# A change to a kernel

A Trainium2 kernel in Tile. Each change is traced through the code before it is run; then its result is given, and at the end why.

## The inputs

From the reference program:

~~~python
D_MODEL = 2048
BATCH = 1
SEQ = 128
DEPTH = 1
DEC_BATCH = 1
DEC_SEQ = 256
PAST_LEN = 128
GRID_W = 64
WA = 512
WB = 512
N_POOL_GROUPS = 4
POOL_GC = WB // N_POOL_GROUPS
POOL_WINDOWS = (2, 4, 8, 16)
WC = 1024
N_HEADS = 4
HEAD_DIM = WC // N_HEADS
CONV_A_WIDTH = 31
FFN_CONV_WIDTH = 3
D_FF = 5632
CHUNK = 64
N_BRANCH = 3
N_MOD = 6
EPS = 1e-6
FORGET_BIAS = 3.0
OFF_GLU = 0
OFF_POOL = OFF_GLU + 2 * WA
OFF_QKV = OFF_POOL + WB
OFF_OG = OFF_QKV + 3 * WC
OFF_GATES = OFF_OG + WC
OFF_MERGE = OFF_GATES + 4 * N_HEADS
N_IN = OFF_MERGE + N_BRANCH * D_MODEL
kernel_name = 'hybrid_diffusion_conv_pool_mlstm_step'
~~~

The reference program's inputs, by name, type and shape:

~~~text
x_prompt: float32 [1, 128, 2048]
x_sample: float32 [1, 256, 2048]
state_C: float32 [1, 1, 2, 4, 256, 256]
state_n: float32 [1, 1, 2, 4, 256]
state_m: float32 [1, 1, 2, 4]
c: float32 [1, 2048]
c_ctx: float32 [2048]
w_ada: float32 [1, 2048, 12288]
b_ada: float32 [1, 12288]
norm_mix_pre: float32 [1, 2048]
norm_mix_post: float32 [1, 2048]
norm_ffn_pre: float32 [1, 2048]
norm_ffn_post: float32 [1, 2048]
w_in: float32 [1, 2048, 11792]
b_in: float32 [1, 11792]
conv_a_w: float32 [1, 31, 512]
conv_a_b: float32 [1, 512]
ln_a_w: float32 [1, 512]
ln_a_b: float32 [1, 512]
w_a_out: float32 [1, 512, 2048]
w_pool: float32 [1, 4, 128, 512]
pool_scale: float32 [1, 2048]
mlstm_norm_w: float32 [1, 1024]
w_c_out: float32 [1, 1024, 2048]
w_out: float32 [1, 2048, 2048]
w_ffn_up: float32 [1, 2048, 11264]
ffn_conv_w: float32 [1, 3, 5632]
ffn_conv_b: float32 [1, 5632]
w_ffn_down: float32 [1, 5632, 2048]
~~~

## The kernel

This version passes the check below. Parts that the changes do not touch are left out, as marked.

~~~python
from collections import deque
from contextlib import ExitStack
import ml_dtypes
import numpy as np
import concourse.bacc as bacc
import concourse.bass as bass
import concourse.tile as tile
from concourse import bass_utils, mybir
from concourse._compat import with_exitstack
F32 = mybir.dt.float32
F32R = mybir.dt.float32r
BF16 = mybir.dt.bfloat16
AF = mybir.ActivationFunctionType
ALU = mybir.AluOpType
PSUM = bass.MemoryType.PSUM
P = 128
D = 2048
KD = D // P
SEQ = 128
LAT = 256
NT = SEQ + LAT
HW = NT + 2
GRID_W = 64
ROWS = LAT // GRID_W
WA = 512
WC = 1024
NH = 4
HD = WC // NH
TAPS = 31
HALF = TAPS // 2
DFF = 5632
NF = DFF // P
EPS = 1e-6
NEG = -1.0e30
PIECE = 1024
CBUF = HALF + (SEQ + HALF) + ROWS * (GRID_W + HALF)
# ... lines 37 to 43 stand in the diff
    ("norm_mix_post", KD),
    ("norm_ffn_pre", KD),
    ("norm_ffn_post", KD),
    ("b_in", 93),
    ("conv_a_w", 4 * TAPS),
    ("conv_a_b", 4),
    ("ln_a_w", 4),
    ("ln_a_b", 4),
    ("pool_scale", KD),
    ("mlstm_norm_w", 8),
    ("ffn_conv_w", 3 * NF),
    ("ffn_conv_b", NF),
    ("pool_edge", 26),
# ... lines 57 to 63 left out
T_GLU, T_POOL, T_Q, T_K, T_V, T_OG, T_GATE, T_MERGE = 0, 8, 12, 20, 28, 36, 44, 45
class Piece:
    def __init__(self, src, shape, use, after=None, before=None, vec=None, early=False, onload=None,
                 whole=False):
        self.src = src
        self.shape = shape
        self.use = use
        self.after = after or []
        self.before = before
        self.vec = vec
        self.early = early
        self.onload = onload
        self.whole = whole
@with_exitstack
def body(ctx: ExitStack, tc: tile.TileContext, i, o):
    nc = tc.nc
    ctx.enter_context(tc.manual_schedule())
    act, dve, pe, sync, gp = nc.scalar, nc.vector, nc.tensor, nc.sync, nc.gpsimd
    def open_pool(name, side):
        cm = tc.tile_pool(name=name, bufs=1, side=side, reuse_waits="tile")
# ... lines 84 to 86 left out
    cp = ctx.enter_context(tc.tile_pool(name="const", bufs=1, side="left"))
    wp = ctx.enter_context(tc.tile_pool(name="wp", bufs=1, side="left"))
    hp = ctx.enter_context(tc.tile_pool(name="hp", bufs=1, side="left"))
    psp = ctx.enter_context(tc.tile_pool(name="psp", bufs=1, space=PSUM))
    uid = [0]
    def name(base):
        uid[0] += 1
        return f"{base}{uid[0]}"
    def bank(b, shape=(P, 512)):
        return psp.tile(list(shape), F32, name=name("ps"), tag=f"bank{b}")
    rot = {"acc": 3, "bg": 0}
    def accbank():
        rot["acc"] = (rot["acc"] + 1) % 4
        return bank(rot["acc"])
    def bgbank():
        rot["bg"] = (rot["bg"] + 1) % 4
        return bank(4 + rot["bg"])
    def tmp(tag="t", n=NT, bufs=4, dt=F32):
        return cp.tile([P, n], dt, name=name(tag), tag=tag, bufs=bufs)
    vec = cp.tile([P, NV], F32, name="vec")
    condT = cp.tile([P, KD, 2], F32, name="condT")
    ident = cp.tile([P, P], F32, name="ident")
    identb = cp.tile([P, P], BF16, name="identb")
    pair = cp.tile([4, 2], F32, name="pair")
    ones = cp.tile([P, P], F32, name="ones")
    eps = cp.tile([P, 1], F32, name="eps")
    S1 = cp.tile([P, KD, 2], F32, name="S1")
    H1 = cp.tile([P, KD, 2], F32, name="H1")
    MODR = cp.tile([P, 4, KD, 2, 2], F32, name="MODR")
# ... lines 116 to 122 stand in the diff
    dve.memset(eps, EPS)
    def v(n, c=0, w=1):
        return vec[:, VOFF[n] + c : VOFF[n] + c + w]
    def vb(n, c, w):
        return v(n, c, w).unsqueeze(2).broadcast_to([P, w, 2])
    def split(hi, lo, src):
        act.activation(hi, src, AF.Copy)
        dve.tensor_sub(lo, src, hi.bitcast(F32))
    class Pair:
        def __init__(self, pool, shape, tag, bufs=1):
            self.hi = pool.tile(shape, F32R, name=name(tag + "h"), tag=tag + "h", bufs=bufs)
            self.lo = pool.tile(shape, F32R, name=name(tag + "l"), tag=tag + "l", bufs=bufs)
    def mm3(out, wh, wl, x, xl, first, last):
        pe.matmul(out, wh, x, start=first, stop=False, skip_group_check=True)
        pe.matmul(out, wh, xl, start=False, stop=False, skip_group_check=True)
        pe.matmul(out, wl, x, start=False, stop=last, skip_group_check=True)
    NRAW, NHI, NLO, AHEAD = 4, 3, 3, 2
    ERAW, EHI, EAHEAD = 6, 4, 3
    stream = []
    bgq = [deque(), deque(), deque()]
    def run_stream():
        n = len(stream)
        raws, his, vraws = {}, {}, {}
        free = {True: ERAW, False: NRAW}
        def load(j):
            pc = stream[j]
            if pc.early:
                t = app.tile([P, PIECE], F32, name=name("eraw"), tag="eraw", bufs=ERAW)
            else:
                t = wp.tile([P, PIECE], F32, name=name("raw"), tag="raw", bufs=NRAW)
            f = int(np.prod(pc.shape))
            dst = t[:, :f]
            if len(pc.shape) > 1:
                dst = dst.rearrange("p (a b) -> p a b", a=pc.shape[0])
            if pc.onload is not None:
                pc.onload()
            sync.dma_start(dst, pc.src)
            raws[j] = (t, f)
            free[pc.early] -= 1
        def dosplit(j):
            pc = stream[j]
            t, f = raws.pop(j)
            if pc.whole:
                src = t[:, :f]
                if len(pc.shape) > 1:
                    src = src.rearrange("p (a b) -> p a b", a=pc.shape[0])
                his[j] = (src, None)
                return
            free[pc.early] += 1
# ... lines 172 to 174 left out
            if pc.early:
                hi = app.tile([P, PIECE], F32R, name=name("ehi"), tag="ehi", bufs=EHI)
                lo = app.tile([P, PIECE], F32R, name=name("elo"), tag="elo", bufs=EHI)
            else:
                hi = wp.tile([P, PIECE], F32R, name=name("whi"), tag="whi", bufs=NHI)
                lo = wp.tile([P, PIECE], F32R, name=name("wlo"), tag="wlo", bufs=NLO)
# ... lines 181 to 189 left out
        mmj = [j for j in range(n) if stream[j].vec is None]
        state = {"ld": 0, "sp": 0}
        def load_ahead():
            while state["ld"] < n and free[stream[state["ld"]].early]:
                load(state["ld"])
                state["ld"] += 1
        def split_to(j):
            while state["sp"] < min(j, n):
                dosplit(state["sp"])
                state["sp"] += 1
# ... lines 200 to 202 left out
        for q, j in enumerate(mmj):
            pc = stream[j]
# ... lines 205 to 211 left out
            pc.use(*his.pop(j))
            if pc.whole:
                free[pc.early] += 1
# ... lines 215 to 217 left out
            pend = list(pc.after)
            for b in bgq:
                if b:
                    b.popleft()()
            if len(bgq[2]) > 2:
                bgq[2].popleft()()
# ... lines 224 to 227 left out
    def flush_bg(which=(0, 1, 2)):
        for w in which:
            while bgq[w]:
                bgq[w].popleft()()
# ... lines 232 to 235 left out
    gp.dma_start(ident, i["ident"])
    gp.dma_start(identb, i["identb"])
    gp.dma_start(pair, i["pair"])
    def sqrt_table():
        act.activation(tmp("dm", 1, bufs=1), eps, AF.Sqrt)
# ... lines 241 to 244 left out
    gp.memset(cs4.bitcast(F32), 0.0)
    dve.tensor_mul(cs, condT, sg)
    act.activation(cs4[:, :, 0:2], cs, AF.Copy)
    dve.tensor_sub(cs4[:, :, 2:4], cs, cs4[:, :, 0:2].bitcast(F32))
    R = {}
    def token_sums(ps, ss, first, last):
        for t in range(3):
            pe.matmul(ps[:, 384 + t : 385 + t], ss[:, t * P : (t + 1) * P], ones[:, 0:1], start=first and t == 0,
                      stop=last, skip_group_check=True)
    def token_scale(ps, key):
        c = tmp("rc", 3, bufs=1)
        act.activation(c, ps[:, 384:387], AF.Sqrt, bias=eps, scale=1.0 / D)
        dve.reciprocal(c, c)
        for t in range(3):
            pe.matmul(ps[:, t * P : (t + 1) * P], c[:, t : t + 1].broadcast_to([P, P]), ident, start=t == 0, stop=True,
                      skip_group_check=True)
        r = cp.tile([P, NT], F32, name=name("r"), tag="rscale")
        act.activation(r, ps[:, :NT], AF.Copy)
        R[key] = r
    def rms_scale(ss, key, ps):
        token_sums(ps, ss, True, True)
        token_scale(ps, key)
    def sumsq_tile(ss, src, first):
        if first:
            act.activation(ss, src, AF.Square)
        else:
            t = tmp()
            act.activation(t, src, AF.Square)
            dve.tensor_add(ss, ss, t)
    def rms1_part(k):
        def f():
            if k == 0:
                R["ss1"] = cp.tile([P, NT], F32, name="ss1", tag="ss")
            sumsq_tile(R["ss1"], x1[:, k], k == 0)
        return f
    def rms1_end():
        ps = bank(7)
        pe.matmul(ps[:, :NT], ones, R["ss1"], start=True, stop=True)
        t = tmp()
        act.activation(t, ps[:, :NT], AF.Sqrt, bias=eps, scale=1.0 / D)
# ... lines 285 to 290 stand in the diff
            st["t"] = tmp()
            dve.tensor_mul(st["t"], x1[:, k], R["r1"])
        def p2():
# ... lines 294 to 300 stand in the diff
        def p3():
            dve.tensor_sub(hx[k].lo, st["t"], hx[k].hi.bitcast(F32))
        return p1, p2, p3
    ada = {}
    def ada_use(g, q):
        def f(hi, lo):
            if q == 0:
                ada[g] = bank(4 + g % 2)
            ps = ada[g]
            for a in range(2):
                k = 2 * q + a
                if lo is None:
                    pe.matmul(ps[0:2], cs[:, k], hi[:, a], start=False, stop=k == KD - 1, skip_group_check=True)
                    continue
                pe.matmul(ps, cs4[:, k], hi[:, a], start=k == 0, stop=False, skip_group_check=True)
                pe.matmul(ps, cs4[:, k], lo[:, a], start=False, stop=k == KD - 1, skip_group_check=True)
        return f
    def ada_rows(g):
        def f():
            row = app.tile([4, 512], F32, name=name("row"), tag="row", bufs=2)
            act.activation(row, ada[g][0:4, :], AF.Copy)
            if g < 7:
                bgq[1].append(lambda: None)
            bgq[1].append(lambda: ada_cols(g, row))
        return f
    def ada_cols(g, row):
        ps = bank(6)
        for c in range(4):
            pe.matmul(ps[:, 2 * c : 2 * c + 2], row[:, c * P : (c + 1) * P], pair, start=True, stop=True,
                      skip_group_check=True)
        bgq[1].append(lambda: ada_mod(g, ps))
    def ada_mod(g, ps):
        k = 2 * g
        pv = ps[:, 0:8].rearrange("p (k c) -> p k c", c=2)
        dve.scalar_tensor_tensor(S1[:, k : k + 2], pv[:, 0:2], 1.0, vb("b_ada", KD + k, 2), ALU.add, ALU.add)
        dve.tensor_mul(S1[:, k : k + 2], S1[:, k : k + 2], vb("norm_mix_pre", k, 2))
        dve.tensor_add(H1[:, k : k + 2], pv[:, 2:4], vb("b_ada", k, 2))
# ... lines 338 to 343 left out
        if g < 7:
            bgq[1].extend((a1, both(a2, b1), both(b2, a3), b3))
        else:
            a1()
            b1()
            bgq[1].extend((both(a2, b2), both(a3, b3)))
    bgq[0].append(lambda: None)
    for k in range(0, KD, 3):
        bgq[0].append(lambda k=k: [rms1_part(c)() for c in range(k, min(k + 3, KD))])
    bgq[0].append(rms1_end)
    acc = {}
    EARLY = (T_GATE, T_GLU + 4, T_GLU, T_GLU + 5)
    def early_use(g):
        def f(hi, lo):
            for c, t in enumerate(EARLY):
                if g == 0:
                    acc["z", t] = bank(c)
                w = slice(c * P, (c + 1) * P)
                for a in range(2):
                    k = 2 * g + a
                    mm3(acc["z", t][:, :NT], hi[:, a, w], lo[:, a, w], hx[k].hi, hx[k].lo, k == 0, k == KD - 1)
        return f
    def early_piece(g, **kw):
        return Piece(i["w_in0"][g], (2, 512), early_use(g), **kw)
    def part_use(t, b, k0, k1):
        def f(hi, lo):
            if k0 == 0:
                acc["z", t] = bank(b)
            ps = acc["z", t][:, :NT]
            for k in range(k0, k1):
                mm3(ps, hi[:, k - k0], lo[:, k - k0], hx[k].hi, hx[k].lo, k == 0, k == KD - 1)
        return f
    def part_piece(t, b, k0, k1, **kw):
        return Piece(i["w_in"][t, :, k0:k1], (k1 - k0, P), part_use(t, b, k0, k1), **kw)
    TX, TY = T_GLU + 1, T_GLU + 6
    for g in range(8):
        for q in range(8):
            stream.append(Piece(i["w_ada1"][g, :, 2 * q : 2 * q + 2], (2, 512), ada_use(g, q), early=True,
                                whole=g < 2 and q % 2 == 1,
                                after=[ada_rows(g)] if q == 7 else None,
                                onload=(lambda c=q // 2: load_x(c)) if g == 0 and q % 2 else None))
            if q == 2 and g > 1:
                stream.append(early_piece(g - 2))
# ... lines 387 to 410 left out
    def dense_use(key, part, nparts, x=None):
        def f(hi, lo):
            src = x if x is not None else hx
# ... lines 414 to 421 left out
    def dense(key, src, after, before=None, x=None):
        for part in range(2):
            stream.append(Piece(src[:, 8 * part : 8 * part + 8], (8, P), dense_use(key, part, 2, x),
                                after=after if part == 1 else None, before=before if part == 0 else None))
    def zt(t, after, before=None):
# ... lines 427 to 434 left out
    def rowt(n, tag, bufs=1, p=36):
# ... lines 436 to 445 left out
        act.activation(e, e, AF.Exp, scale=-1.0)
# ... lines 447 to 525 left out
        ps = bgbank()
# ... lines 527 to 531 left out
        ps = bgbank()
# ... lines 533 to 546 left out
    def za_after(c):
        def f():
            b = cv("cbuf", CBUF)
            gp.memset(b, 0.0)
            ps, s, bias = acc[("z", T_GLU + c)], glu["s", c], v("b_in", T_GLU + c)
# ... lines 552 to 562 left out
    def conv_part(c, q):
        def f():
            b = glu["b", c]
            if q == 0:
                glu["acc"] = Z["p"].tile([P, CPOS], F32, name=name("cacc"), tag="cacc")
# ... lines 568 to 624 left out
    def pool_after(g):
        def f():
# ... lines 627 to 636 left out
            def ctx_sum():
                cur = b0
                step = 1
                off = 0
# ... lines 641 to 660 left out
            def row(tl, r, m=1):
# ... lines 662 to 689 left out
    HDS = {}
# ... lines 691 to 720 left out
    def v_use(h, part):
        def f(hi, lo):
# ... lines 723 to 725 left out
            outs = (b0[:, 0:HD], b0[:, HD : 2 * HD], b1[:, 0:HD])
            for a in range(4):
                k = 4 * part + a
                for t in range(3):
                    xh, xl = hx[k].hi[:, t * P : (t + 1) * P], hx[k].lo[:, t * P : (t + 1) * P]
# ... lines 731 to 745 left out
    def head_parts(h):
        W = {}
# ... lines 748 to 752 left out
        def s1():
# ... lines 754 to 756 left out
            for d in range(2):
                ps = bank(4 + d)
                r = 32 * d + h
                pe.matmul(ps, ident[0:36, r : r + 1].broadcast_to([36, P]), Z["NM"], start=True, stop=False,
                          skip_group_check=True)
# ... lines 762 to 770 left out
            for c in range(2):
                pe.matmul(psy[:, 0:SEQ], k[c][:, 0:SEQ], q[c][:, 0:SEQ], start=c == 0, stop=c == 1,
                          skip_group_check=True)
            for c in range(2):
                pe.matmul(psy[:, SEQ + c * P : SEQ + (c + 1) * P], k[c][:, 0:SEQ], ident, start=False, stop=True,
                          skip_group_check=True)
            W["sx"], W["sy"] = psx, psy
        def s2():
            for d in range(2):
                D = zp.tile([P, 512], F32, name=name("D"), tag="DA" if d == 0 else "DB")
                full, part = half[d]
# ... lines 782 to 784 left out
        def s3():
            for d in range(2):
                D = W["D", d]
                full, part = half[d]
                off = LAT * (full - 1)
                dve.tensor_mul(D[:, 0:LAT], D[:, 0:LAT], W["sx"][:, off : off + LAT])
                off = LAT * (part - 1) + P * (part - 1)
# ... lines 792 to 798 left out
        def unit_pe(n):
            d, t = units[n]
            D, vt = W["D", d], HDS["v", h]
            full, part = half[d]
# ... lines 803 to 819 left out
        def unit_post(n):
# ... lines 821 to 827 left out
            dn = tmp("dn", 1, bufs=2)
# ... lines 829 to 854 left out
        def s11():
            ss = W["ss"]
# ... lines 857 to 881 left out
    stream.append(early_piece(7, before=early_end, after=[open_z, gates_after, zb_after(0), za_after(0), zb_after(1)]))
    stream.append(part_piece(TX, 7, 14, 16, after=[za_after(1)]))
    stream.append(part_piece(TY, 4, 14, 16, after=[zb_after(2)]))
# ... lines 885 to 887 left out
    for h in range(NH):
        for part in range(4):
            stream.append(Piece(i["w_v"][h, :, 4 * part : 4 * part + 4], (4, HD), v_use(h, part),
                                before=v_before(h) if part == 0 else None,
                                after=[v_after(h)] if part == 3 else None))
# ... lines 893 to 909 left out
        conditions(lambda n: pool.tile([P, PIECE], F32, name=name("cb"), tag=f"cb{n}"))
    def conditions(alloc):
        MX["junk"], MX["silu"] = alloc(4), 0
        MX["cb"] = [[alloc(2 * c + h) for h in range(2)] for c in range(2)]
        def part(c, h):
# ... lines 915 to 917 left out
                dve.tensor_mul(t, t, MX["junk"])
# ... lines 919 to 921 left out
        for c in range(2):
            for h in range(2):
                part(c, h)
    def gate_after(n, b):
        def f():
            t = T_MERGE + 16 * b + n
            s = tmp("sig", bufs=3)
            act.activation(s, acc[("z", t)][:, :NT], AF.Sigmoid, bias=v("b_in", t))
            MX["s", b] = s
        return f
    def ab_use(n):
        def f(hi, lo):
            ps, ps2 = bgbank(), bgbank()
            MX["a"], MX["b"] = ps, ps2
            x = Z["ya"]
            for k in range(4):
                mm3(ps[:, :NT], hi[:, k], lo[:, k], x.hi[:, k], x.lo[:, k], k == 0, k == 3)
            g = n // 4
            x = Z["pl"]
            mm3(ps2[:, :NT], hi[:, 4], lo[:, 4], x.hi[:, g], x.lo[:, g], True, True)
        return f
    def ab_after(n):
        def f():
            m = MX["p"].tile([P, NT], F32, name=name("mix"), tag=f"mix{n}")
            dve.tensor_mul(m, MX["s", 0], MX["a"][:, :NT])
            t = tmp()
            dve.scalar_tensor_tensor(t, MX["b"][:, :NT], v("pool_scale", n), MX["s", 1], ALU.mult, ALU.mult)
# ... lines 949 to 951 left out
    def c_use(n):
        def f(hi, lo):
            ps = bgbank()
            MX["c"] = ps
            x = Z["hc"]
            for k in range(8):
                mm3(ps[:, :NT], hi[:, k], lo[:, k], x.hi[:, k], x.lo[:, k], k == 0, k == 7)
        return f
    def c_after(n):
        def f():
            t = tmp()
# ... lines 963 to 965 left out
    def ada2(m, n, half):
        def f(raw):
            assert MX["silu"] == 4
            for c in range(2):
                dve.scalar_tensor_tensor(MX["junk"], raw, 1.0, MX["cb"][c][half], ALU.mult, ALU.mult,
                                         accum_out=MODR[:, m, n, c, half : half + 1])
        return f
    a2 = deque()
    for m in range(3):
        for n in range(KD):
            for half in range(2):
                a2.append(Piece(i["w_ada2"][m, n, :, PIECE * half : PIECE * (half + 1)], (PIECE,), None,
                                vec=ada2(m, n, half)))
    def interleave(k=1):
        for _ in range(k):
            if a2:
                stream.append(a2.popleft())
    for n in range(KD):
# ... lines 984 to 987 left out
        stream.append(Piece(i["w_br"][n, :, 0:5], (5, P), ab_use(n),
                            before={0: open_mx, KD - 1: lambda: split_mixes()}.get(n), after=[ab_after(n)]))
        stream.append(Piece(i["w_br"][n, :, 5:13], (8, P), c_use(n), after=[c_after(n)]))
    mixp = [None] * KD
    X = {}
    def scaled(out, src, G, k):
        act.activation(out[:, :SEQ], src[:, :SEQ], AF.Copy, scale=G[:, k, 0:1])
        act.activation(out[:, SEQ:NT], src[:, SEQ:NT], AF.Copy, scale=G[:, k, 1:2])
    def scaled_v(out, src, G, k):
        dve.tensor_scalar_mul(out[:, :SEQ], src[:, :SEQ], G[:, k, 0:1])
        dve.tensor_scalar_mul(out[:, SEQ:NT], src[:, SEQ:NT], G[:, k, 1:2])
    def open_x():
        close_pool(br_cm[0])
        cm, pool = open_pool("xp", "left")
        ctx.push(cm)
        X["x"] = pool.tile([P, KD, NT], F32, name="x2")
        X["p"] = pool
        for c in range(4):
            gp.dma_start(X["x"][:, 4 * c : 4 * c + 4], i["xT"][:, 4 * c : 4 * c + 4])
        for k in range(NMIX0, KD):
            split_mix(k)
# ... lines 1009 to 1015 stand in the diff
    def split_mixes():
        for k in range(NMIX0):
            split_mix(k)
    mo = [None] * KD
    ss2 = cp.tile([P, NT], F32, name="ss2", tag="ss")
    def wo_after(n):
        def f():
            t = MX["p"].tile([P, NT], F32, name=name("mo"), tag=f"mix{n}")
            ps = acc[("wo", n)][:, :NT]
            mo[n] = t
            if n < KD - 1:
                scaled(t, ps, G1, n)
                sumsq_tile(ss2, ps, n == 0)
            else:
                R["sq"] = tmp()
                act.activation(R["sq"], ps, AF.Square)
                scaled(t, ps, G1, n)
            if n == KD - 2:
                sqrt_table()
                bgq[1].append(wo_sums)
                bgq[1].append(lambda: finish_ffn())
        return f
    def wo_sums():
        R["ps2"] = bgbank()
        token_sums(R["ps2"], ss2, True, False)
    for n in range(KD):
        dense(("wo", n), i["w_out"][n], [wo_after(n)], before=open_x if n == 0 else None, x=mixp)
        if n > 1:
            interleave(2)
        if n == KD - 2:
            assert not a2
    assert not a2
    def mod_sum(m):
        t = tmp("ms", 2 * KD, bufs=1).rearrange("p (k c) -> p k c", c=2)
        dve.tensor_add(t, MODR[:, m, :, :, 0], MODR[:, m, :, :, 1])
        return t
    def finish_g1():
        dve.tensor_add(G1, mod_sum(0), vb("b_ada", 2 * KD, KD))
        dve.tensor_mul(G1, G1, vb("norm_mix_post", 0, KD))
    def finish_ffn():
        dve.tensor_add(H2, mod_sum(1), vb("b_ada", 3 * KD, KD))
# ... lines 1057 to 1064 stand in the diff
        dve.tensor_add(out, src, X["x"][:, k])
    ss3 = cp.tile([P, NT], F32, name="ss3", tag="ss")
    HU = {}
    def h2_a(k):
        if k < KD:
            residual(k, mo[k], R["ps2"][:, :NT] if k == 0 else R["r2"], X["x"][:, k])
    def h2_b(k):
        if k < KD:
            x = X["x"][:, k]
# ... lines 1074 to 1080 stand in the diff
            if k == 0:
                act.activation(ss3, x, AF.Square)
            else:
                HU["s", k] = tmp()
                act.activation(HU["s", k], x, AF.Square)
    def h2_c(k):
        if k < KD:
            dve.tensor_sub(hx[k].lo, HU[k], hx[k].hi.bitcast(F32))
            if k:
                dve.tensor_add(ss3, ss3, HU["s", k])
    def h2_step(k):
        h2_a(k + 1)
        h2_b(k)
        h2_c(k)
    def open_f():
        flush_bg()
        token_sums(R["ps2"], R["sq"], False, True)
        token_scale(R["ps2"], "r2")
# ... lines 1099 to 1101 left out
    def close_mx():
        close_pool(mx_cm[0])
        cm, pool = open_pool("fp", "right")
        ctx.push(cm)
        F["p"] = pool
        rms_scale(ss3, "r3", bank((rot["acc"] + 1) % 4))
    fx = [None] * NF
    NUP0 = 6
    def up0_use(k):
        def f(hi, lo):
            for c in range(NUP0):
                if k == 0:
                    acc["up", c] = accbank() if c < 2 else bank(2 + c)
                w = slice(c * P, (c + 1) * P)
                mm3(acc["up", c][:, :HW], hi[:, w], lo[:, w], hx[k].hi, hx[k].lo, k == 0, k == KD - 1)
            h2_step(k + 2)
# ... lines 1118 to 1124 stand in the diff
        def f():
            bgq[2].extend((first, taps, last))
        def first():
            pu, pg = acc[("up", 2 * n)], acc[("up", 2 * n + 1)]
            r = R["r3"]
            hb = tmp("hb", 4, bufs=2)
            act.activation(hb[:, 0:2], pu[:, NT:HW], AF.Copy)
            act.activation(hb[:, 2:4], pg[:, NT:HW], AF.Copy)
            g = tmp()
            dve.tensor_mul(g, pg[:, :NT], r)
            u = tmp()
            dve.tensor_mul(u, pu[:, :NT], r)
            st.update(hb=hb, g=g, u=u)
        def taps():
            g, hb = st["g"], st["hb"]
            act.activation(g[:, :SEQ], g[:, :SEQ], AF.Identity, bias=hb[:, 2:3])
            act.activation(g[:, SEQ:], g[:, SEQ:], AF.Identity, bias=hb[:, 3:4])
            y = tmp()
            w = [v("ffn_conv_w", 3 * n + j) for j in range(3)]
            act.activation(y, g, AF.Identity, bias=v("ffn_conv_b", n), scale=w[1])
            st["y"] = y
            for dst, src, wj in (
                ((1, SEQ), (0, SEQ - 1), w[0]),
                ((0, SEQ - 1), (1, SEQ), w[2]),
                ((SEQ + GRID_W, NT), (SEQ, NT - GRID_W), w[0]),
                ((SEQ, NT - GRID_W), (SEQ + GRID_W, NT), w[2]),
            ):
                a = y[:, dst[0] : dst[1]]
                dve.scalar_tensor_tensor(a, g[:, src[0] : src[1]], wj, a, ALU.mult, ALU.add)
        def last():
            y, u, hb = st["y"], st["u"], st["hb"]
            act.activation(y, y, AF.Gelu_apprx_tanh)
            t = f_tile(n)
            dve.scalar_tensor_tensor(t[:, :SEQ], u[:, :SEQ], hb[:, 0:1], y[:, :SEQ], ALU.add, ALU.mult)
# ... lines 1159 to 1164 stand in the diff
                acc["up", t] = accbank()
            for a in range(8):
                k = 8 * part + a
                mm3(acc["up", t][:, :HW], hi[:, a], lo[:, a], hx[k].hi, hx[k].lo, k == 0, k == KD - 1)
        return f
    for k in range(KD):
        stream.append(Piece(i["w_up0"][k], (NUP0 * P,), up0_use(k), before=open_f if k == 0 else None,
                            after=[close_mx] + [up_after(n) for n in range(NUP0 // 2)] if k == KD - 1 else None))
    a3 = deque()
    for n in range(KD):
        for half in range(2):
            a3.append(Piece(i["w_ada2"][3, n, :, PIECE * half : PIECE * (half + 1)], (PIECE,), None,
                            vec=ada2(3, n, half)))
    for t in range(NUP0, 2 * NF):
        for part in range(2):
# ... lines 1180 to 1295 stand in the diff
    kk, n = w.shape
    return np.ascontiguousarray(w.reshape(kk // P, P, n // P, P).transpose(2, 1, 0, 3))
def _layout(a):
    f = np.float32
    w_in, b_in = a["w_in"][0], a["b_in"][0]
    og = 2 * WA + 512 + 3 * WC
    ga = og + WC
    mg = ga + 4 * NH
    gw = np.zeros((D, P), f)
    gb = np.zeros((P,), f)
    for src, dst in ((0, 0), (2, 32), (1, 64), (3, 96)):
        gw[:, dst : dst + NH] = w_in[:, ga + src * NH : ga + (src + 1) * NH]
        gb[dst : dst + NH] = b_in[ga + src * NH : ga + (src + 1) * NH]
    w_in_t = _tiles(np.concatenate([w_in[:, :ga], gw, w_in[:, mg:]], axis=1))
    b_in_t = np.concatenate([b_in[:ga], gb, b_in[mg:]])
    early = w_in_t[[T_GATE, T_GLU + 4, T_GLU, T_GLU + 5]]
    w_in0 = np.ascontiguousarray(early.reshape(4, P, 8, 2, P).transpose(2, 1, 3, 0, 4)).reshape(8, P, 2, 512)
    vo = 2 * WA + 512 + 2 * WC
    w_v = np.ascontiguousarray(w_in[:, vo : vo + WC].reshape(KD, P, NH, HD).transpose(2, 1, 0, 3))
    b_v = np.ascontiguousarray(b_in[vo : vo + WC].reshape(NH, HD))
    w_ada = a["w_ada"][0].reshape(D, 6, D)
    pair = np.stack([w_ada[:, 1], w_ada[:, 0]], axis=1).reshape(KD, P, 2, 8, 256)
    w_ada1 = np.ascontiguousarray(pair.transpose(3, 1, 0, 2, 4).reshape(8, P, KD, 512))
    w_ada2 = np.ascontiguousarray(w_ada[:, 2:6].transpose(1, 2, 0)).reshape(4, KD, P, D)
    w_br = np.concatenate(
        [
            _tiles(a["w_a_out"][0]),
            np.stack([a["w_pool"][0][n // 4][:, (n % 4) * P : (n % 4 + 1) * P] for n in range(KD)])[:, :, None, :],
            _tiles(a["w_c_out"][0]),
        ],
        axis=2,
    )
    up = _tiles(a["w_ffn_up"][0])
# ... lines 1329 to 1341 stand in the diff
        "norm_mix_post": _ft(a["norm_mix_post"][0]),
        "norm_ffn_pre": _ft(a["norm_ffn_pre"][0]),
        "norm_ffn_post": _ft(a["norm_ffn_post"][0]),
        "b_in": _ft(b_in_t),
        "conv_a_w": a["conv_a_w"][0].reshape(TAPS, 4, P).transpose(2, 1, 0).reshape(P, -1),
        "conv_a_b": _ft(a["conv_a_b"][0]),
        "ln_a_w": _ft(a["ln_a_w"][0]),
        "ln_a_b": _ft(a["ln_a_b"][0]),
        "pool_scale": _ft(a["pool_scale"][0]),
        "mlstm_norm_w": _ft(a["mlstm_norm_w"][0]),
        "ffn_conv_w": a["ffn_conv_w"][0].reshape(3, NF, P).transpose(2, 1, 0).reshape(P, -1),
        "ffn_conv_b": _ft(a["ffn_conv_b"][0]),
    }
# ... lines 1355 to 1359 left out
    vecs["pool_edge"] = np.broadcast_to(np.array(edge, f), (P, len(edge)))
    vec = np.ascontiguousarray(np.concatenate([vecs[n] for n, _ in VEC_PARTS], axis=1).astype(f, copy=False))
    x = np.concatenate([a["x_prompt"][0], a["x_sample"][0]], axis=0)
    xT = np.ascontiguousarray(x.T.reshape(KD, P, NT).transpose(1, 0, 2))
    cond2 = np.stack([a["c_ctx"], a["c"][0]])
    condT = np.ascontiguousarray(cond2.reshape(2, KD, P).transpose(2, 1, 0))
    cn = np.concatenate([a["state_C"][0, 0], a["state_n"][0, 0][..., None]], axis=-1)
    cn = np.ascontiguousarray(cn.reshape(2, NH, 2, P, HD + 1).transpose(1, 3, 0, 2, 4))
    m0 = np.zeros((36, 1), f)
    m0[0:NH, 0] = a["state_m"][0, 0, 0]
    m0[32 : 32 + NH, 0] = a["state_m"][0, 0, 1]
    s, t = np.arange(P)[:, None], np.arange(P)[None, :]
    fwd = np.where(s <= t, 0.0, NEG)
    bwd = np.where(s >= t, 0.0, NEG)
    mask = np.stack([fwd, bwd], axis=1).astype(ml_dtypes.bfloat16)
    ident = np.eye(P, dtype=f)
    pairm = np.array([[1, 0], [0, 1], [1, 0], [0, 1]], f)
    return {
        "xT": xT, "condT": condT, "cond2": cond2, "vec": vec, "w_ada1": w_ada1, "w_ada2": w_ada2, "w_in": w_in_t,
        "w_v": w_v, "b_v": b_v, "w_br": w_br, "w_out": _tiles(a["w_out"][0]), "w_in0": w_in0, "w_up0": w_up0, "w_up": w_up, "w_down": w_down,
        "cn": cn, "m0": m0, "mask": mask,
        "ident": ident, "identb": ident.astype(ml_dtypes.bfloat16), "pair": pairm,
    }
def kernel(**inputs):
    a = {n: np.asarray(x) for n, x in inputs.items()}
# ... lines 1385 to 1396 stand in the diff
        np.ascontiguousarray(y[:SEQ])[None],
        np.ascontiguousarray(y[SEQ:])[None],
        np.ascontiguousarray(cn[..., :HD])[None, None],
        np.ascontiguousarray(cn[..., HD])[None, None],
        np.ascontiguousarray(np.stack([m[0:NH], m[32 : 32 + NH]]))[None, None],
    )
~~~

## The check

Each version is built for the chip and then run in the instruction-level simulator with its race detector on. The run must end, and the outputs must be finite and agree with the reference within bounds. A version can fail by a data race, a semaphore race, a deadlock, NaN or inf, wrong values, a read of memory that it has not written, or a refusal by the build. The simulator fills memory that was never written with NaN and refuses most reads of bytes that still belong to an earlier tile. Tile gives a tile its slot at its first write; tiles of one tag take their slots in the order in which the code first writes them, while other ready work may be reordered; a deadlock over slots is found when the kernel is built. The race detector takes semaphore waits and drains, with what follows from them, as order. Queue order serves between TensorE's matmuls and transposes, except in the row-tile case below; on another engine it does not order a compute instruction's write after an earlier compute instruction's read, whatever the distance. It also counts as data races, when nothing orders them, two engines on one PSUM bank and 32-partition quadrant, reads included; two matmuls from different row tiles of one tiling mode into one bank and quadrant; and two Pool instructions in which different Q7 cores both read or both write the same 16 partitions, the cores being counted from each operand's start partition. A wait on an engine's compute instruction covers its earlier compute instructions. Most reads of SBUF or PSUM bytes last written under another tensor's name are refused, padding included.

## Change 1, to the kernel above

~~~diff
--- before.py
+++ after.py
@@ -37,7 +37,8 @@
 CPOS = CBUF - 2 * HALF
 CLAT0 = HALF + SEQ + HALF
 CROW = GRID_W + HALF
-GROUPS = (6, 5, 5)
+HALF_D = 1024
+NB = 512
 VEC_PARTS = (
     ("b_ada", 6 * KD),
     ("norm_mix_pre", KD),
@@ -116,7 +117,9 @@
     G1 = cp.tile([P, KD, 2], F32, name="G1")
     S2 = cp.tile([P, KD, 2], F32, name="S2")
     H2 = cp.tile([P, KD, 2], F32, name="H2")
-    G2 = cp.tile([P, KD, 2], F32, name="G2")
+    G2 = cp.tile([P, 2, KD], F32, name="G2")
+    dp = ctx.enter_context(tc.tile_pool(name="dp", bufs=1, space=bass.MemoryType.DRAM))
+    G2D = dp.tile([2, D], F32, name="G2D")
     act.dma_start(condT, i["condT"])
     act.dma_start(vec, i["vec"])
     dve.memset(ones, 1.0)
@@ -285,6 +288,13 @@
         R["r1"] = app.tile([P, NT], F32, name="r1")
         dve.reciprocal(R["r1"], t)
     hx = [None] * KD
+    class Two:
+        pass
+    def h_pair(tag, n):
+        t = hp.tile([P, 2, n], F32R, name=name("hx"), tag=tag)
+        pr = Two()
+        pr.hi, pr.lo = t[:, 0], t[:, 1]
+        return pr
     def make_h(k):
         st = {}
         def p1():
@@ -294,7 +304,7 @@
             t = st["t"]
             act.activation(t[:, :SEQ], t[:, :SEQ], AF.Identity, bias=H1[:, k, 0:1], scale=S1[:, k, 0:1])
             act.activation(t[:, SEQ:], t[:, SEQ:], AF.Identity, bias=H1[:, k, 1:2], scale=S1[:, k, 1:2])
-            pr = Pair(hp, [P, HW], f"hx{k}")
+            pr = h_pair(f"hx{k}", HW)
             pr.hi, pr.lo = pr.hi[:, :NT], pr.lo[:, :NT]
             act.activation(pr.hi, t, AF.Copy)
             hx[k] = pr
@@ -1009,7 +1019,7 @@
         finish_g1()
     NMIX0 = 10
     def split_mix(k):
-        pr = Pair(hp, [P, HW], f"hx{k}")
+        pr = h_pair(f"hx{k}", HW)
         split(pr.hi[:, :NT], pr.lo[:, :NT], mix[k])
         pr.hi, pr.lo = pr.hi[:, :NT], pr.lo[:, :NT]
         mixp[k] = pr
@@ -1057,8 +1067,10 @@
         dve.scalar_tensor_tensor(S2, mod_sum(2), 1.0, vb("b_ada", 4 * KD, KD), ALU.add, ALU.add)
         dve.tensor_mul(S2, S2, vb("norm_ffn_pre", 0, KD))
     def finish_g2():
-        dve.tensor_add(G2, mod_sum(3), vb("b_ada", 5 * KD, KD))
-        dve.tensor_mul(G2, G2, vb("norm_ffn_post", 0, KD))
+        g = G2.rearrange("p c k -> p k c")
+        dve.tensor_add(g, mod_sum(3), vb("b_ada", 5 * KD, KD))
+        dve.tensor_mul(g, g, vb("norm_ffn_post", 0, KD))
+        bgq[0].append(g2_rows)
     F = {}
     def residual(k, src, r, out):
         dve.tensor_mul(src, src, r)
@@ -1074,7 +1086,7 @@
             u = tmp("sig", HW, bufs=3)
             scaled(u, x, S2, k)
             act.activation(u[:, NT:], H2[:, k], AF.Copy)
-            pr = Pair(hp, [P, HW], f"hx{k}")
+            pr = h_pair(f"hx{k}", HW)
             act.activation(pr.hi, u, AF.Copy)
             hx[k] = pr
             HU[k] = u
@@ -1118,7 +1130,7 @@
         return f
     def f_tile(n):
         if n % 3 == 0:
-            F["t"] = F["p"].tile([P, 3, NT], F32, name=name("f"), tag=f"f{n // 3}")
+            F["t"] = F["p"].tile([P, min(3, NF - n), NT], F32, name=name("f"), tag=f"f{n // 3}")
         return F["t"][:, n % 3]
     def up_after(n):
         st = {}
@@ -1159,6 +1171,9 @@
             dve.scalar_tensor_tensor(t[:, SEQ:], u[:, SEQ:], hb[:, 1:2], y[:, SEQ:], ALU.add, ALU.mult)
             fx[n] = t
         return f
+    def turn_x2():
+        for c in range(4):
+            bgq[0].extend(x2_rows(c))
     def up_use(t, part):
         def f(hi, lo):
             if part == 0:
@@ -1180,116 +1195,121 @@
             bf = None
             if t == NUP0 + 2 and part == 0:
                 bf = lambda: conditions(
-                    lambda n: F["p"].tile([P, 3 * NT], F32, name=name("cb"), tag=f"f{10 + n}")[:, :PIECE])
+                    lambda n: F["p"].tile([P, 3 * NT], F32, name=name("cb"), tag=f"f{9 + n}")[:, :PIECE])
             elif t == 2 * NF - 1 and part == 1:
                 bf = lambda: down_start()
+            elif t == NUP0 + 6 and part == 0:
+                bf = lambda: turn_x2()
+            elif t == NUP0 + 50 and part == 0:
+                bf = lambda: finish_g2()
             stream.append(Piece(i["w_up"][t - NUP0, :, 8 * part : 8 * part + 8], (8, P), up_use(t, part), before=bf,
                                 after=[up_after(t // 2)] if t % 2 and part else None))
         if t > NUP0 + 8 and a3:
             stream.append(a3.popleft())
     assert not a3
-    fo = [None] * KD
-    ss4 = cp.tile([P, NT], F32, name="ss4", tag="ss")
+    ss4 = cp.tile([P, 3, 4], F32, name="ss4")
+    sp4 = cp.tile([P, 3], F32, name="sp4")
     DN = {}
+    fo = {}
+    def x2_rows(c):
+        src = X["x"][:, 4 * c : 4 * c + 4]
+        dst = src.rearrange("p k t -> p (k t)")
+        banks = []
+        def turn():
+            for t in range(3):
+                ps = bgbank()
+                for a in range(4):
+                    pe.transpose(ps[:, a * P : (a + 1) * P], src[:, a, t * P : (t + 1) * P], ident)
+                banks.append(ps)
+        def put():
+            for t in range(3):
+                act.activation(dst[:, t * NB : (t + 1) * NB], banks[t], AF.Copy)
+                X["r", t, c] = dst[:, t * NB : (t + 1) * NB]
+        return [turn, put]
+    def g2_rows():
+        ps = bgbank()
+        pe.transpose(ps[0 : 2 * KD, 0:P], G2.rearrange("p c k -> p (c k)"), ident)
+        row = tmp("g2r", P, bufs=1)
+        act.activation(row[0 : 2 * KD], ps[0 : 2 * KD, 0:P], AF.Copy)
+        gp.dma_start(G2D.rearrange("c (k p) -> (c k) p", p=P), row[0 : 2 * KD])
+        g2_load(0)
+    def g2_load(h):
+        t = F["p"].tile([P, 2, HALF_D], F32, name=name("gb"), tag="gb")
+        for c in range(2):
+            gp.dma_start(t[:, c], G2D[c : c + 1, HALF_D * h : HALF_D * (h + 1)].broadcast_to([P, HALF_D]))
+        DN["g", h] = t
     def down_start():
         down_split(0)
         down_split(1)
-        finish_g2()
-    class Two:
-        pass
     def down_split(s):
-        if s >= len(GROUPS) * NF:
+        if s >= 2 * NF:
             return
-        pr = Two()
-        pr.hi = hp.tile([P, NT], F32R, name=name("fsh"), tag=f"hx{s % 3}l")
-        pr.lo = hp.tile([P, NT], F32R, name=name("fsl"), tag=f"hx{3 + s % 3}l")
+        pr = h_pair(f"hx{s % 3}", NT)
         split(pr.hi, pr.lo, fx[s % NF])
         DN["f", s] = pr
-    def down_use(gi, n0, ng, k):
+    def down_mm(ps, x, hi, lo, t, b, first, last):
+        xh, xl = x.hi[:, t * P : (t + 1) * P], x.lo[:, t * P : (t + 1) * P]
+        w = slice(b * NB, (b + 1) * NB)
+        pe.matmul(ps, xh, hi[:, w], start=first, stop=False, skip_group_check=True)
+        pe.matmul(ps, xl, hi[:, w], start=False, stop=False, skip_group_check=True)
+        pe.matmul(ps, xh, lo[:, w], start=False, stop=last, skip_group_check=True)
+    def down_use(h, k):
         def f(hi, lo):
             if k == 0:
-                if gi == 0:
-                    DN["free"] = [4, 5, 6, 7] + [(rot["acc"] + c) % 4 for c in range(1, 5)]
-                use = DN["free"][:ng]
-                DN["free"] = DN["free"][ng:] + use
-                DN["ps", gi] = [bank(b) for b in use]
-            s = gi * NF + k
-            x = DN.pop(("f", s))
-            down_split(s + 2)
-            if gi == 2 and k >= NF - 3:
+                acc4 = [(rot["acc"] + c) % 4 for c in range(1, 5)]
+                free = [4, 5, 6, 7] + acc4[:2] if h == 0 else acc4[2:] + [4, 5, 6, 7]
+                DN["ps", h] = [bank(b) for b in free]
+            ps = DN["ps", h]
+            x = DN.pop(("f", h * NF + k))
+            down_split(h * NF + k + 2)
+            if h == 1 and k >= NF - 3:
                 DN["last"] = DN.get("last", []) + [(k, hi, lo, x)]
                 if k == NF - 1:
-                    down_last(n0, ng)
+                    down_last(ps)
                 return
-            for a in range(ng):
-                w = slice(a * P, (a + 1) * P)
-                mm3(DN["ps", gi][a][:, :NT], hi[:, w], lo[:, w], x.hi, x.lo, k == 0, k == NF - 1)
+            for t in range(3):
+                for b in range(2):
+                    down_mm(ps[2 * t + b], x, hi, lo, t, b, k == 0, k == NF - 1)
+                if k == NF - 1:
+                    for b in range(2):
+                        down_out(h, t, b, ps[2 * t + b])
             if k == NF - 1:
-                down_after(gi, n0, ng)
-        return f
-    on_pe = {k: n for n, k in enumerate(range(1, 14, 2))}
-    pss = {}
-    def out_tile(k):
-        return hp.tile([P, NT], F32, name=name("ot"), tag=f"hx{k}l")
-    def pe_start(k):
-        pss[k] = bank(DN["free"][1 + on_pe[k] % 7])
-        pe.matmul(pss[k][:, :NT], ident, X["x"][:, k], start=True, stop=False, skip_group_check=True)
-    def down_last(n0, ng):
-        rs = bank(DN["free"][0])
-        for k in list(on_pe)[:2]:
-            pe_start(k)
-        for a in range(ng):
-            ps = DN["ps", 2][a][:, :NT]
-            w = slice(a * P, (a + 1) * P)
-            for k, hi, lo, x in DN["last"]:
-                mm3(ps, hi[:, w], lo[:, w], x.hi, x.lo, False, k == NF - 1)
-            q = tmp()
-            act.activation(q, ps, AF.Square)
-            if a < ng - 1:
-                dve.tensor_add(ss4, ss4, q)
-            else:
-                token_sums(rs, ss4, True, False)
-            t = hp.tile([P, NT], F32, name=name("fo"), tag=f"hx{n0 + a}h")
-            scaled_v(t, ps, G2, n0 + a)
-            fo[n0 + a] = t
-        token_sums(rs, q, False, True)
-        token_scale(rs, "r4")
-    def down_after(gi, n0, ng):
-        for a in range(ng):
-            t = hp.tile([P, NT], F32, name=name("fo"), tag=f"hx{n0 + a}h")
-            ps = DN["ps", gi][a][:, :NT]
-            sumsq_tile(ss4, ps, n0 + a == 0)
-            (scaled if a % 2 else scaled_v)(t, ps, G2, n0 + a)
-            fo[n0 + a] = t
-        if gi == 1:
-            sqrt_table()
-    n0 = 0
-    off = 0
-    for gi, ng in enumerate(GROUPS):
+                g2_load(1)
+                sqrt_table()
+        return f
+    def down_out(h, t, b, ps):
+        n = 2 * h + b
+        junk = hp.tile([P, NB], F32, name=name("junk"), tag="hx15")
+        act.activation(junk, ps, AF.Square, accum_out=ss4[:, t, n : n + 1])
+        g = hp.tile([P, NB], F32, name=name("fo"), tag=f"hx{3 + 4 * t + n}")
+        dve.tensor_mul(g, ps, DN["g", h][:, min(t, 1), b * NB : (b + 1) * NB])
+        fo[t, n] = g
+    def down_last(ps):
+        for t in range(3):
+            for b in range(2):
+                for k, hi, lo, x in DN["last"]:
+                    down_mm(ps[2 * t + b], x, hi, lo, t, b, False, k == NF - 1)
+                down_out(1, t, b, ps[2 * t + b])
+                if b == 0:
+                    sp = sp4[:, t : t + 1]
+                    dve.tensor_add(sp, ss4[:, t, 0:1], ss4[:, t, 1:2])
+                    dve.tensor_add(sp, sp, ss4[:, t, 2:3])
+                    dve.tensor_scalar(sp, sp, 1.0 / D, EPS, ALU.mult, ALU.add)
+            if t:
+                down_finish(t - 1)
+        down_finish(2)
+    def down_finish(t):
+        r = tmp("r4", 1, bufs=3)
+        act.activation(r, ss4[:, t, 3:4], AF.Sqrt, bias=sp4[:, t : t + 1], scale=1.0 / D)
+        dve.reciprocal(r, r)
+        for n in range(4):
+            g = fo[t, n]
+            dve.scalar_tensor_tensor(g, g, r, X["r", t, n], ALU.mult, ALU.add)
+            (sync if n % 2 else act).dma_start(o["y"][t * P : (t + 1) * P, n * NB : (n + 1) * NB], g)
+    for h in range(2):
         for k in range(NF):
-            w = ng * P
-            src = i["w_down"][:, off : off + w]
-            off += w
-            stream.append(Piece(src, (w,), down_use(gi, n0, ng, k)))
-        n0 += ng
+            stream.append(Piece(i["w_down"][h, k], (HALF_D,), down_use(h, k)))
     run_stream()
-    def finish(k):
-        t = out_tile(k)
-        if k in on_pe:
-            pe.matmul(pss[k][:, :NT], ident, fo[k], start=False, stop=True, skip_group_check=True)
-            act.activation(t, pss[k][:, :NT], AF.Copy)
-            act.dma_start(o["y"][k], t)
-        else:
-            dve.tensor_add(t, fo[k], X["x"][:, k])
-            sync.dma_start(o["y"][k], t)
-    rest = deque(k for k in on_pe if k not in pss)
-    for k in range(KD):
-        dve.tensor_mul(fo[k], fo[k], R["r4"])
-        if k:
-            finish(k - 1)
-        while rest and len(pss) < 7 + k:
-            pe_start(rest.popleft())
-    finish(KD - 1)
 def _ft(a):
     return np.ascontiguousarray(a.reshape(-1, P).T)
 def _tiles(w):
@@ -1329,13 +1349,7 @@
     w_up = np.ascontiguousarray(np.stack([up[:NF], up[NF:]], axis=1).reshape(2 * NF, P, KD, P))
     w_up0 = np.ascontiguousarray(w_up[:6].transpose(2, 1, 0, 3)).reshape(KD, P, 6 * P)
     w_up = w_up[6:]
-    dn = a["w_ffn_down"][0].reshape(NF, P, D)
-    parts = []
-    n0 = 0
-    for ng in GROUPS:
-        parts.append(dn[:, :, n0 * P : (n0 + ng) * P].transpose(1, 0, 2).reshape(P, -1))
-        n0 += ng
-    w_down = np.ascontiguousarray(np.concatenate(parts, axis=1))
+    w_down = np.ascontiguousarray(a["w_ffn_down"][0].reshape(NF, P, 2, HALF_D).transpose(2, 0, 1, 3))
     vecs = {
         "b_ada": _ft(a["b_ada"][0]),
         "norm_mix_pre": _ft(a["norm_mix_pre"][0]),
@@ -1385,12 +1399,12 @@
     ins = _layout(a)
     nc = bacc.Bacc("TRN2", target_bir_lowering=False, num_devices=1)
     i = {n: nc.dram_tensor(n, x.shape, mybir.dt.from_np(x.dtype), kind="ExternalInput").ap() for n, x in ins.items()}
-    outs = {"y": (KD, P, NT), "cn_out": (NH, 2, 2, P, HD + 1), "m_out": (36, 1)}
+    outs = {"y": (NT, D), "cn_out": (NH, 2, 2, P, HD + 1), "m_out": (36, 1)}
     o = {n: nc.dram_tensor(n, s, F32, kind="ExternalOutput").ap() for n, s in outs.items()}
     with tile.TileContext(nc) as tc:
         body(tc, i, o)
     r = bass_utils.run_bass_kernel_spmd(nc, [ins], core_ids=[0]).results[0]
-    y = np.ascontiguousarray(np.asarray(r["y"]).reshape(D, NT).T)
+    y = np.asarray(r["y"])
     cn = np.asarray(r["cn_out"]).transpose(1, 0, 2, 3, 4).reshape(2, NH, HD, HD + 1)
     m = np.asarray(r["m_out"])[:, 0]
     return (
~~~

### Trace

1. The diff, in order.
 - `GROUPS` goes; `HALF_D=1024` and `NB=512` come.
 - `G2` becomes `[P,2,KD]`; a DRAM pool `dp` holds `G2D [2,D]`.
 - `h_pair` makes one `[P,2,n]` tile on tag `hx{k}`, replacing tags `hx{k}h` and `hx{k}l` in three places.
 - `finish_g2` writes a permuted view and queues `g2_rows`.
 - `f_tile` shrinks its last tile; the condition buffers move to tags `f9`..`f13`.
 - `turn_x2` and `finish_g2` run in the up phase.
 - The down phase puts tokens on partitions, with 2 halves x 44 pieces, 6 banks, `ss4`/`sp4`, and tags `gb`, `g2r`, `r4`, `hx3`..`hx15`.
 - `w_down` and `y` change layout.

2. `h_pair`: `pr.hi, pr.lo = t[:, 0], t[:, 1]`, each `[P,386]` F32R. Slicing to `:NT` and `.bitcast(F32)` act on access patterns. A new `hx{k}` tile now waits for readers of both old parts. Those readers (merge pieces before `split_mixes`, `wo` before `h2_b`) are emitted by `mm3`, which reads hi and lo together, so the release point is unchanged.

3. `x2_rows`: could `put` overwrite a chunk that `turn` still needs? `turn` transposes all 12 blocks of chunk c into three banks before `put` is popped. `dst` is the same 4x384=1536 floats, cut at 0, 512 and 1024. The ACT write follows PE reads of the same tile, a dependency Tile tracks. The last old use of `X["x"]` is `residual` in `up0_use`, before t=12. Block `ps[:, a*P:(a+1)*P]` holds channels 512c+128a.. against tokens t*128.., which is what `X["r", t, c]` must be. Each transpose is a separate overwrite, so clearing bits for the bank loses no data.

4. Banks for the turn: `up0` held 4..7 for `acc["up",2..5]`. Nine closures entered `bgq[2]` at k=15; by t=12 part 0 twelve more pieces have each popped at least one while it held any, so the `first` reads of n=1 and n=2 are out. `turn` for c+1 may reuse a bank of c, but `put` for c stands before it in `bgq[0]`. No cycle.

5. `finish_g2` at t=56: are the `MODR[:,3]` sums there? `a3` holds 32 pieces, one appended for each t from 15 to 46. Twenty matmul pieces separate the last from t=56. The vec handling itself is in left-out lines, but the stream order gives a wide margin. Shapes: `g` is `[P,16,2]`, as are `mod_sum(3)` and `vb`.

6. Condition tags: f9 is first needed at n=27, hence after t=55, past t=46. `f14` is now 2x384=768 floats, smaller than a condition buffer of `3*NT`; the shift to `9+n`, n=0..4, ends at f13 and avoids enlarging its slot.

7. `g2_rows`: the transpose of `[P,32]` gives `ps[0:32,0:128]`; row (c,k), column p. `G2D` viewed `(c k) p` puts it at channel 128k+p. ACT writes exactly the 32 rows that the DMA reads. `g2_load(0)` reads `G2D`; ordering on the gp queue alone would not suffice, since the Trainium skill's DMA page requires the completion semaphore, but `G2D` is a Tile tile, whose read after write gets that wait. `g2_load(1)` reuses `gb` after all six `down_out` calls of half 0.

8. Down banks: at h=0, `free` = 4,5,6,7 and the banks of t=84 and t=85. `up_after(42)` is queued after t=85 and four pieces (t=86, 87) follow, enough to emit its `first`. At h=1, `acc4[2:]` holds t=86 and 87, read early in half 0, then 4..7, read by `down_out(0, 0..1, b)`. The six banks are distinct in each half.

9. `down_split`: s=0 and 1 are made before t=87 part 1, which reads hx8..hx15 only; part 0 has been issued. In `down_use(h,k)`, split s+2 takes the tag of s-1, whose matmuls are out. At s=85 it makes 87 on the tag of 84 (k=40), not deferred. The deferred k=41,42,43 hold three weight pairs in `NHI=3` slots, and no later split asks for one.

10. `down_mm`: stationary xh `[128,128]`, moving `hi[:, w]` with 512 columns, output exactly one bank. Both operands are F32R. `start` is true once per bank at k=0; the deferred calls use False. The last call stops.

11. `down_out`: `junk` on hx15 and `fo` on hx(3+4t+n), 3..14, are all distinct and fit 3088 bytes. ACT and DVE both read one bank; these are accesses to one tensor, which Tile serializes across engines. `min(t, 1)` picks condition 0 for tokens 0..127 and 1 for the rest. `accum_out` fills a separate column, n=0,1 in half 0 and 2,3 in half 1.

12. `down_finish`: `sp` = (s0+s1+s2)/D+EPS after column 2 is written; the Sqrt adds column 3/D. Reciprocal, times `g`, plus x2: the old formula. Its three `r4` slots cover three t. Output rows t*128, columns n*512 match `(NT, D)`. Host `w_down[h,k]` is `[P,1024]`, row 128k+p, matching `fx[k]`.

13. Space in the FFN phase, padded to 32 bytes. cp from printed tiles: vec 615 floats 2464, small constants 3264, about 512 set aside for left-out tiles, `t` 6144, `sig` 4704, `rscale` and `ss` 3072, small temporaries about 320, new g2r/ss4/sp4/r4 704; about 21184. wp: 16384+24576=40960. hp: 16x3104=49664 (was 32x1568=50176). xp 24576. fp: 14x4608+3072+8192=75776 (was 69120). Sum 212160, against about 212,800. Margin about 650 bytes, with further left-out cp tiles uncounted. The sum stays under, but this is thin. In earlier phases the net growth is 704-512=192 bytes.

14. Weighing: indices, banks and slot orders close on their lines. The riskiest new access is the in-place turn of `X["x"]`, closed by `put` following `turn` in `bgq[0]` and by Tile's dependency. The remaining doubt is the space total; a refusal would come first if a hidden const tile exceeded the margin, but no printed line shows one. A pass is expected.

Verdict before the run: it passes the check (chance of passing: 77 in 100).

### Result

The version passed the check. It also gave the right result on a Trainium2 chip.

## Why change 1 passed

A near version deadlocked:

~~~text
DeadlockException: Deadlock detected!
Tile ps1827_11249 (needed by I-11250, InstMatmult from kernel.py::1220) is waiting for a slot of tag 'bank6' of pool 'psp' (bufs=1); all of that tag's slots are held by ps1731_10668.
Tile raw1843_11327 (needed by I-11328, InstDMACopy from kernel.py::162) is waiting for a slot of tag 'raw' of pool 'wp' (bufs=4); all of that tag's slots are held by raw1816_11158, raw1819_11182, raw1822_11206, raw1836_11283.
If the tiles on a line above must be live at the same time, raise bufs= for their tag or give some of them another tag.
  line 1402, in kernel: with tile.TileContext(nc) as tc:
~~~

From that version to this one:

~~~diff
--- before.py
+++ after.py
@@ -1185,5 +1185,5 @@
     for k in range(KD):
         stream.append(Piece(i["w_up0"][k], (NUP0 * P,), up0_use(k), before=open_f if k == 0 else None,
-                            after=[close_mx, turn_x2] + [up_after(n) for n in range(NUP0 // 2)] if k == KD - 1 else None))
+                            after=[close_mx] + [up_after(n) for n in range(NUP0 // 2)] if k == KD - 1 else None))
     a3 = deque()
     for n in range(KD):
@@ -1199,4 +1199,6 @@
             elif t == 2 * NF - 1 and part == 1:
                 bf = lambda: down_start()
+            elif t == NUP0 + 6 and part == 0:
+                bf = lambda: turn_x2()
             elif t == NUP0 + 50 and part == 0:
                 bf = lambda: finish_g2()
~~~

The easiest place to break was the timing of `turn`, whose `bgbank()` calls take banks 4..7. `up0_use` puts `acc["up", 2]` to `acc["up", 5]` in those banks, and only the `first` closures of n=1 and n=2 in `bgq[2]` read them out.

The near version called `turn_x2` in the `after` list of k = 15, ahead of the `up_after` calls. Each piece pops `bgq[0]` before `bgq[2]`, and `first` for n=2 is the seventh of nine closures there. The transposes therefore came before the reads that free the banks. The message shows this: an `InstMatmult` needs ps1827 in `bank6`, held by ps1731, likely `acc["up", 4]`. The wait for tag `raw` is likely a consequence, since blocked matmuls stop the weight pieces from draining.

The passing version starts the turn with `elif t == NUP0 + 6 and part == 0`. The twelve pieces of t = 6..11 come first and pop `bgq[2]` at least once each while it holds anything, so all nine closures are out. Later chunks are safe because `bgq[0].extend(x2_rows(c))` places each `put` before the next `turn`.

The rule comes from the message and the stated slot rule: with bufs=1, a tag's next tile needs the last one's readers to be able to run first.

The trace in hindsight. Step 4 decided it: it counted nine closures against twelve pieces, which is what the near version lacked. Two details are false. Step 3 says "The last old use of `X["x"]` is `residual`"; `h2_b(15)` reads it later, in `scaled` and in the Square, though still in `up0_use`. Step 5 says "Twenty matmul pieces"; t = 47..55 gives 18, and the margin holds. The space total of 212160 recounts, but it rests on guesses for left-out tiles and small temporaries; the result settles that the kernel fits. Steps 2, 5 and 13 leaned partly on left-out lines. The chip run also gave the right values.

To carry over. When background work that takes rotating PSUM banks is moved or added, count the queued closures that still have to read those banks, and check that they are able to run first; if the pieces issued before it pop them all, they are.
